# A change to a kernel

A Trainium2 kernel in raw Bass. Each change is traced through the code before it is run; then its result is given, and at the end why.

## The inputs

From the reference program:

~~~python
D_MODEL = 1024
BATCH = 1
SEQ = 1024
DEPTH = 2
GRID_W = 64
CTX_LEN = 256
HEAD_DIM = 64
BLOCK = 128
EPS = 1e-6
ROPE_BASE = 10000.0
DIFF_HEADS = 4
DIFF_V = 2 * HEAD_DIM
SWA_Q_HEADS = 8
SWA_KV_HEADS = 2
SWA_GROUP = SWA_Q_HEADS // SWA_KV_HEADS
WINDOW = 128
MLA_HEADS = 8
MLA_Q_LORA = 512
MLA_KV_LORA = 256
MLA_NOPE = 64
MLA_ROPE = 32
MLA_QK = MLA_NOPE + MLA_ROPE
MLA_V = 64
NA_HEADS = 8
NA_ROWS_MAX = 8
NA_COLS = 16
D_FF = 4 * D_MODEL
N_EVEN = (DEPTH + 1) // 2
N_ODD = DEPTH // 2
EVEN_SPLITS = (DIFF_HEADS * 2 * HEAD_DIM, DIFF_HEADS * 2 * HEAD_DIM, DIFF_HEADS * DIFF_V,
               SWA_Q_HEADS * HEAD_DIM, SWA_KV_HEADS * HEAD_DIM, SWA_KV_HEADS * HEAD_DIM)
ODD_SPLITS = (MLA_Q_LORA, MLA_KV_LORA, MLA_ROPE,
              NA_HEADS * HEAD_DIM, NA_HEADS * HEAD_DIM, NA_HEADS * HEAD_DIM)
EVEN_IN = sum(EVEN_SPLITS)
ODD_IN = sum(ODD_SPLITS)
MIX_OUT = DIFF_HEADS * DIFF_V + SWA_Q_HEADS * HEAD_DIM
kernel_name = 'hybrid_diffusion_prefix_trunk'
~~~

The reference program's inputs, by name, type and shape:

~~~text
x: float32 [1, 1024, 1024]
c: float32 [1, 1024]
ctx: float32 [1, 256, 1024]
c_ctx: float32 [1024]
ada_w: float32 [2, 1024, 6144]
ada_b: float32 [2, 6144]
norm1_g: float32 [2, 1024]
norm2_g: float32 [2, 1024]
w_out: float32 [2, 1024, 1024]
mlp_w1: float32 [2, 1024, 4096]
mlp_w2: float32 [2, 4096, 1024]
ev_w_in: float32 [1, 1024, 2304]
diff_q_g: float32 [1, 64]
diff_k_g: float32 [1, 64]
diff_lam: float32 [1, 4, 64]
diff_subln_g: float32 [1, 128]
swa_q_g: float32 [1, 64]
swa_k_g: float32 [1, 64]
swa_sink: float32 [1, 8]
od_w_in: float32 [1, 1024, 2336]
mla_qa_g: float32 [1, 512]
mla_kva_g: float32 [1, 256]
mla_wq_up: float32 [1, 512, 768]
mla_wkv_up: float32 [1, 256, 1024]
mla_q_g: float32 [1, 96]
mla_k_g: float32 [1, 96]
na_q_g: float32 [1, 64]
na_k_g: float32 [1, 64]
na_rpb: float32 [1, 8, 15, 31]
~~~

## The kernel

This version passes the check below. Parts that the changes do not touch are left out, as marked.

~~~python
from collections import namedtuple
from contextlib import ExitStack, contextmanager
import math
import numpy as np
import concourse.bass as bass
from concourse import mybir
ALU = mybir.AluOpType
ACT = mybir.ActivationFunctionType
AX = mybir.AxisListType
F32 = mybir.dt.float32
F32R = mybir.dt.float32r
P = 128
D_MODEL = 1024
KT = D_MODEL // P
SEQ = 1024
CTX = 256
TOK = SEQ + CTX
NT = TOK // P
LT = SEQ // P
GRID_W = 64
HD = 64
EPS = 1e-6
MASKED = -2.0 ** 100
DIFF_HEADS = 4
# ... lines 25 to 29 left out
NA_HEADS, NA_COLS, NA_ROWS = 8, 16, 8
# ... lines 31 to 48 left out
def shape_constants():
# ... lines 50 to 67 left out
    before, after = np.where(c >= q, 0, MASKED), np.where(c <= q, 0, MASKED)
# ... lines 69 to 75 left out
    first, last = np.zeros((2, P, P), np.float32)
# ... lines 77 to 84 left out
        def sb(name, shape, dt=F32):
            return st.enter_context(nc.sbuf_tensor(name, shape, dt))
# ... lines 87 to 89 left out
        self.ident = sb("ident_sb", [P, P])
# ... lines 91 to 105 left out
        self.mix = [dram(f"mix{i}", [TOK, D_MODEL]) for i in range(2)]
        self.bias = dram("rpb_bias", [GRID_W, NA_HEADS * RPB_R, GRID_W])
        self.biasT = dram("rpb_biasT", [GRID_W, RPB_R + 1, NA_HEADS, GRID_W])
def opening(k):
# ... lines 110 to 112 left out
    with phase(nc, "open", names) as s, ExitStack() as st:
        def sb(name, shape, dt=F32):
            return st.enter_context(nc.sbuf_tensor(name, shape, dt))
# ... lines 116 to 139 left out
        with nc.Block() as block:
            @block.sync
            def _(sp):
                sp.dma_start(k.ident[:], i["ident"]).then_inc(s.consts, 16)
# ... lines 144 to 159 left out
            def _(pe):
# ... lines 161 to 163 left out
                pe.transpose(k.ps[:, CB, 64:160], brows[:], k.ident[0:96, 0:96]).then_inc(s.rowsT, 1)
# ... lines 165 to 201 left out
            def _(act):
                act.wait_ge(s.cols, 2)
                nc.scalar.activation(tmp[:], cols[:, 0:16], ACT.Exp, scale=-1.0).then_inc(s.neg, 1)
# ... lines 205 to 223 left out
            def _(dve):
# ... lines 225 to 229 left out
                nc.vector.tensor_copy(k.identr[:], k.ident[:]).then_inc(s.ones, 1)
# ... lines 231 to 234 left out
                nc.vector.tensor_scalar(tmp[:], tmp[:], 1.0, None, ALU.add).then_inc(s.e1, 1)
# ... lines 236 to 238 left out
                nc.vector.tensor_tensor(sil[:], cols[:, 0:16], tmp[:], ALU.mult).then_inc(s.silu, 1)
# ... lines 240 to 244 left out
                def modulation(n):
# ... lines 246 to 251 left out
                    nc.vector.tensor_tensor(msum[:], part[:, :, 0:2], bcols[:, c:c + HF].unsqueeze(2).broadcast_to([P, HF, 2]),
                                            ALU.add).then_inc(s.m1, 1)
                    dve.wait_ge(s.m1, n + 1)
                    m = k.mods[:, l, j, f0:f0 + HF]
                    nc.vector.tensor_tensor(m, msum[:], part[:, :, 2:4], ALU.add).then_inc(s.modd, 1)
                    if j in (1, 4):
                        c = (16 if j == 1 else 32) + l * KT + f0
                        dve.wait_ge(s.modd, n + 1)
                        nc.vector.scalar_tensor_tensor(out=m, in0=m, scalar=1.0,
                                                       in1=cols[:, c:c + HF].unsqueeze(2).broadcast_to([P, HF, 2]),
                                                       op0=ALU.add, op1=ALU.mult).then_inc(s.m0, 1)
# ... lines 263 to 276 left out
def norm_stats(k, name, n_tok):
    nc = k.nc
    with phase(nc, name, "sq acc sum root") as s, ExitStack() as st:
# ... lines 280 to 282 left out
        with nc.Block() as block:
# ... lines 284 to 294 left out
            def _(dve):
                for f in range(KT):
# ... lines 297 to 299 left out
                    else:
                        dve.wait_ge(s.acc, f)
                        nc.vector.tensor_tensor(acc[:, 0:n_tok], acc[:, 0:n_tok], sq[:, f % 2, 0:n_tok],
                                                ALU.add).then_inc(s.acc, 1)
# ... lines 304 to 337 left out
def modulated(k, pool, s, h, modt, i, p, first):
# ... lines 339 to 344 left out
    nc.gpsimd.tensor_tensor(h[:], k.xT[:, :, q], k.rstd[:, q].unsqueeze(1).broadcast_to([P, KT, P]),
                            ALU.mult).then_inc(s.fbase, 1)
    pool.wait_ge(s.fbase, nth)
    pool.sem_inc(s.pooled, 1)
    nc.gpsimd.tensor_tensor(h[:], h[:], modt[:, tile, 0].squeeze(1).unsqueeze(2).broadcast_to([P, KT, P]),
                            ALU.mult).then_inc(s.fscale, 1)
    pool.wait_ge(s.fscale, nth)
    pool.sem_inc(s.pooled, 1)
    nc.gpsimd.tensor_tensor(h[:], h[:], modt[:, tile, 1].squeeze(1).unsqueeze(2).broadcast_to([P, KT, P]),
                            ALU.add).then_inc(s.fmod, 1)
class Unit:
    def __init__(self, c0, width, heads=0, gain=None, gain_scale=1.0, rope=False, dst=None, base=0, v=0, v_dst=None):
        self.c0, self.width, self.heads, self.gain, self.gain_scale = c0, width, heads, gain, gain_scale
        self.rope, self.dst, self.base, self.v, self.v_dst = rope, dst, base, v, v_dst
def project(k, name, layer, w_in, col0, n_cols, units):
# ... lines 360 to 370 left out
    with phase(nc, name, names) as s, ExitStack() as st:
        def sb(nm, shape, dt=F32):
            return st.enter_context(nc.sbuf_tensor(f"{name}_{nm}", shape, dt))
# ... lines 374 to 394 left out
        with nc.Block() as block:
            @block.sync
            def _(sp):
# ... lines 398 to 402 left out
                def store_heads(n, i, p):
# ... lines 404 to 406 left out
                    sp.dma_start(dst[:, :, bass.ds(at_tile(i, p) * P, P)], stage[:, n, 0:u.heads]).then_inc(
# ... lines 408 to 427 left out
            def _(pe):
# ... lines 429 to 446 left out
                def turn(n, i, p, free):
                    u = units[hu[n]]
                    pe.wait_ge(s.lo, done(i, p, HU, n))
                    if free:
                        pe.wait_ge(s.tc, done(i, p - 1, HU, n))
                    for x in range(u.heads):
                        mm = pe.transpose(k.ps[:, TB + 2 * n + x // 4, (x % 4) * P:(x % 4 + 1) * P],
                                          f32(qh[n][:, x].rearrange("p a d -> p (a d)")), k.ident[:])
                    mm.then_inc(s.tr, 1)
# ... lines 456 to 465 left out
            def _(act):
                def modulate(i, p):
# ... lines 468 to 471 left out
                    for f in range(KT):
                        a = nc.scalar.activation(h[:, f], h[:, f], ACT.Identity,
                                                 scale=modt[:, bass.ds(t, 1), 0, f],
                                                 bias=modt[:, bass.ds(t, 1), 1, f])
                    a.then_inc(s.fmod, 1)
                def squares(j, i, p, first):
# ... lines 478 to 481 left out
                    nc.scalar.activation(sq[:, 0:u.heads * HD], k.ps[:, j, 0:u.heads * HD], ACT.Square).then_inc(s.sq, 1)
# ... lines 483 to 485 left out
                def values(j, i, p, first):
                    u = units[j]
                    act.wait_ge(s.mm, done(i, p, U, j))
                    if not first:
                        act.wait_ge(v_stored(j, p), i * 16)
                    nc.scalar.copy(vst[vu.index(j)][:, p], k.ps[:, j, u.heads * HD:u.heads * HD + u.v]).then_inc(s.vc, 1)
                def stage_heads(n, i, p, free):
# ... lines 493 to 496 left out
                    nc.scalar.copy(stage[:, n, 0:u.heads],
                                   k.ps[:, TB + 2 * n:TB + 2 * n + 2].rearrange("p b (x q) -> p (b x) q", q=P)[:, 0:u.heads]).then_inc(s.tc, 1)
# ... lines 499 to 518 left out
            def _(dve):
# ... lines 520 to 526 left out
                for n, j in enumerate(hu):
                    if units[j].gain_scale != 1.0:
                        nc.vector.tensor_scalar(gain[n][:], gain[n][:], units[j].gain_scale, None, ALU.mult).then_inc(s.modt, 1)
                scaled = 2 + sum(1 for j in hu if units[j].gain_scale != 1.0)
                def base(i, p, first):
# ... lines 532 to 534 left out
                    nc.vector.tensor_tensor(h[:], k.xT[:, :, q], k.rstd[:, q].unsqueeze(1).broadcast_to([P, KT, P]),
                                            ALU.mult).then_inc(s.fbase, 1)
# ... lines 537 to 543 left out
                def heads(j, i, p, first):
# ... lines 545 to 551 left out
                    nc.vector.tensor_reduce(rs[:, 0:H], v3(sq), AX.X, ALU.add).then_inc(s.red, 1)
                    nc.vector.tensor_tensor(v3(y), v3(k.ps[:, j]), gain[n][:].unsqueeze(1).broadcast_to([P, H, HD]),
                                            ALU.mult).then_inc(s.y, 1)
# ... lines 555 to 558 left out
                    nc.vector.tensor_tensor(v3(y), v3(y), rs[:, 0:H].unsqueeze(2).broadcast_to([P, H, HD]),
                                            ALU.mult).then_inc(s.yn, 1)
                    dve.wait_ge(s.yn, me)
                    if ropes:
                        cos = rope[:, 0, bass.ds(at_tile(i, p), 1)].broadcast_to([P, H, HD])
                        nc.vector.tensor_tensor(v3(w_), v3(y), cos, ALU.mult).then_inc(s.w, 1)
                        dve.wait_ge(s.w, me)
                        dve.wait_ge(s.u, me)
                        nc.vector.tensor_tensor(y[:, 0:W], w_[:, 0:W], u_[:, 0:W], ALU.add).then_inc(s.yf, 1)
# ... lines 568 to 579 left out
                def pair(i, first, last):
                    for p in range(2):
                        more = not (last and p == 1)
                        if more:
                            base(i, p + 1, False)
                        for x, j in enumerate(hu):
                            heads(j, i, p, first)
                            if x == 0 and more:
# ... lines 588 to 590 left out
            def _(pool):
                if ropes:
                    def pair(i, first, last):
                        for p in range(2):
                            for n, j in enumerate(hu):
                                H = units[j].heads
# ... lines 597 to 599 left out
                                for b in range(2):
                                    ins = nc.gpsimd.tensor_tensor(v5(u_)[:, :, :, b], v5(y)[:, :, :, 1 - b],
                                                                  sin[:, :, :, b].broadcast_to([P, H, 2, HD // 4]), ALU.mult)
                                ins.then_inc(s.u, 1)
                    walk_pairs(pool, pair)
def project_low_rank(k, name, layer, w_in, col0, n_cols, rank, rank_gain, w_up, heads_gain, gain_scale, base, with_values):
# ... lines 606 to 612 left out
    with phase(nc, name, names) as s, ExitStack() as st:
        def sb(nm, shape, dt=F32):
            return st.enter_context(nc.sbuf_tensor(f"{name}_{nm}", shape, dt))
# ... lines 616 to 644 left out
        with nc.Block() as block:
# ... lines 646 to 672 left out
            def _(pe):
# ... lines 674 to 687 left out
                def turn_low(i, p, free):
# ... lines 689 to 691 left out
                    for a in range(2):
                        for f in range(RT):
                            mm = pe.transpose(k.ps[:, LB + a, f * P:(f + 1) * P], f32(lowc[:, a, f * P:(f + 1) * P]), k.ident[:])
                    mm.then_inc(s.at, 1)
                def up_products(i, p, free, first):
                    pe.wait_ge(s.atc, n1(i, p))
                    if free:
                        pe.wait_ge(s.y if not with_values else s.vc, n1(i, p - 1))
                    if first:
                        pe.wait_ge(s.ulo, RT)
                    for c0, n in UC:
                        for f in range(RT):
                            o, c = ups[:, c0:c0 + n], slice(c0, c0 + n)
                            pe.matmul(o, lowT[:, 0, f], uh[:, f, c], start=(f == 0), stop=False)
                            pe.matmul(o, lowT[:, 0, f], ul[:, f, c], start=False, stop=False)
                            mm = pe.matmul(o, lowT[:, 1, f], uh[:, f, c], start=False, stop=(f == RT - 1))
                    mm.then_inc(s.up, 1)
                def turn_heads(i, p, free):
                    pe.wait_ge(s.lo, n1(i, p))
                    for b in range(4):
                        if free or b >= 2:
                            pe.wait_ge(s.tc, batch(i, p, b - 2))
                        for x in range(4):
                            mm = pe.transpose(k.ps[0:D, TB + b % 2, x * P:(x + 1) * P],
                                              f32(qh[:, 2 * b + x // 2, x % 2]), k.ident[:])
                        mm.then_inc(s.tr, 1)
                products(0, 0, True)
                def pair(i, first, last):
                    for p in range(2):
# ... lines 721 to 729 stand in the diff
            def _(act):
                def low_rank(i, p, first):
                    act.wait_ge(s.mm, n1(i, p))
                    if with_values:
# ... lines 734 to 741 left out
                    nc.scalar.activation(lr[:], lsum[:], ACT.Sqrt, bias=k.eps[:], scale=1.0 / rank).then_inc(s.rl, 1)
# ... lines 743 to 747 left out
                def heads(i, p, first):
                    act.wait_ge(s.up, n1(i, p))
                    if with_values:
                        if not (first and p == 0):
                            act.wait_ge(s.lo, n1(i, p - 1))
                        if not first:
                            act.wait_ge(s.va0 if p == 0 else s.va1, i * 16)
                        up3 = ups.rearrange("p (h d) -> p h d", d=MLA_NOPE + MLA_V)
                        nc.scalar.copy(y[:, :, 0:MLA_NOPE], up3[:, :, 0:MLA_NOPE])
                        nc.scalar.copy(y[:, :, MLA_NOPE:D], kr[:, p:p + 1].broadcast_to([P, H, R])).then_inc(s.kn, 1)
                        nc.scalar.copy(vst[:, p].rearrange("p (h d) -> p h d", d=MLA_V), up3[:, :, MLA_NOPE:]).then_inc(s.vc, 1)
                        act.wait_ge(s.kn, n1(i, p))
                        if not (first and p == 0):
                            act.wait_ge(s.red, n1(i, p - 1))
                        nc.scalar.activation(sq[:], y[:], ACT.Square).then_inc(s.sqd, 1)
                    else:
# ... lines 764 to 769 stand in the diff
                    for b in range(4):
                        act.wait_ge(s.tr, batch(i, p, b))
                        if free:
                            act.wait_ge((s.qd0, s.qd1, s.qd2, s.qd3)[b], at_tile(i, p) * 16)
                        nc.scalar.copy(stage[:, b], k.ps[0:D, TB + b % 2].rearrange("p (x q) -> p x q", q=P)).then_inc(s.tc, 1)
                cut_hi(nc, act, s, raw, wh, KT, n_raw)
                for f in range(RT):
                    act.wait_ge(s.ur0 if f % 2 == 0 else s.ur1, 16 * (f // 2 + 1))
                    nc.scalar.copy(uh[:, f], uraw[:, f % 2]).then_inc(s.uhi, 1)
                low_rank(0, 0, True)
                def pair(i, first, last):
                    for p in range(2):
# ... lines 782 to 790 stand in the diff
            def _(dve):
                for w in range(2):
                    dst = modt[:, 0:LT, :, :] if w == 0 else modt[:, LT:NT, :, :]
                    n = LT if w == 0 else NT - LT
                    for c, part in ((0, 1), (1, 0)):
# ... lines 796 to 798 left out
                nc.vector.tensor_scalar(gain[:], gain[:], gain_scale, None, ALU.mult).then_inc(s.modt, 1)
# ... lines 800 to 806 left out
                def low_rank(i, p, first):
# ... lines 808 to 813 left out
                    nc.vector.scalar_tensor_tensor(out=low[:], in0=k.ps[:, IB[p % 2], 0:rank], scalar=lr[:, 0:1], in1=rgain[:],
                                                   op0=ALU.mult, op1=ALU.mult).then_inc(s.low, 1)
# ... lines 816 to 821 left out
                def heads(i, p, first):
                    me = n1(i, p)
                    dve.wait_ge(s.sqd, me)
                    nc.vector.tensor_reduce(rs[:], sq[:], AX.X, ALU.add).then_inc(s.red, 1)
# ... lines 826 to 828 left out
                    nc.vector.tensor_tensor(y[:], src, gain[:].unsqueeze(1).broadcast_to([P, H, D]), ALU.mult).then_inc(s.y, 1)
# ... lines 830 to 833 left out
                    nc.vector.tensor_tensor(y[:], y[:], rs[:].unsqueeze(2).broadcast_to([P, H, D]), ALU.mult).then_inc(s.yn, 1)
# ... lines 835 to 839 left out
                    nc.vector.tensor_tensor(w_[:], rot, rope[:, 0, t].broadcast_to([P, H, R]), ALU.mult).then_inc(s.w, 1)
                    v5 = lambda ap: ap.rearrange("p h (a b d) -> p h a b d", a=2, b=2)
                    sin = v5(rope[:, 1, t])
                    for b in range(2):
                        ins = nc.vector.tensor_tensor(v5(u_[:])[:, :, :, b], v5(rot)[:, :, :, 1 - b],
                                                      sin[:, :, :, b].broadcast_to([P, H, 2, R // 4]), ALU.mult)
# ... lines 846 to 848 left out
                    nc.vector.tensor_tensor(rot, w_[:], u_[:], ALU.add).then_inc(s.yf, 1)
# ... lines 850 to 864 left out
                def pair(i, first, last):
                    for p in range(2):
# ... lines 867 to 870 left out
                        heads(i, p, first)
# ... lines 872 to 882 left out
def bias_pad(k, rpb):
    nc = k.nc
    HR = NA_HEADS * RPB_R
    with phase(nc, "pad", "zero rows rowsR wide wideR turned bias") as s, ExitStack() as st:
        rows, rowsR = (st.enter_context(nc.sbuf_tensor(n, [HR, PADW + 1], F32)) for n in ("pad_rows", "pad_rowsR"))
# ... lines 888 to 894 left out
        with nc.Block() as block:
# ... lines 896 to 906 left out
            def _(sp):
# ... lines 908 to 914 left out
                sp.dma_start(k.bias.rearrange("c r k -> r c k"), falling(wide)).then_inc(s.bias, 16)
                sp.wait_ge(s.turned, 1)
                sp.dma_start(k.biasT[:, 0:RPB_R].rearrange("k r h c -> (r h) k c"), turned[:]).then_inc(s.bias, 16)
                sp.wait_ge(s.bias, 32)
class Piece:
    def __init__(self, q, runs, masks=(), bias=None):
        self.q, self.masks, self.bias = q, masks, bias
# ... lines 922 to 932 left out
        self.width = col
# ... lines 934 to 940 left out
def neighbour_pieces():
    out = []
    for q in range(LT):
# ... lines 944 to 946 left out
        out.append(Piece(q, [(SEQ, CTX), (rows[0] * GRID_W, n * GRID_W)],
                         bias=(rows[0] - 2 * q + NA_ROWS - 1, n, rows[1] > rows[0])))
# ... lines 949 to 957 left out
        self.block, self.key, self.q, self.n, self.first, self.last = block, key, q, n, first, last
# ... lines 959 to 970 left out
def attend(k, name, pieces, heads, load_head, parts, v_width, mix, mix_col, sink=None, bias=None):
    nc = k.nc
    NQ = len(pieces)
    PAIRS = heads // 2
    BANK = 512
    head_steps, head_blocks = steps_of_head(pieces)
    NS, NB = len(head_steps), len(head_blocks)
    V, NU, BLOCKS = 2 * NS, 2 * NQ, 2 * NB
# ... lines 979 to 999 left out
    with phase(nc, name, names) as s, ExitStack() as st:
        def sb(nm, shape, dt=F32):
            return st.enter_context(nc.sbuf_tensor(f"{name}_{nm}", shape, dt))
# ... lines 1003 to 1008 left out
        negmax = sb("nm", [P, BLOCKS, 4], F32R if sink is not None else F32)
# ... lines 1010 to 1026 left out
        def scores(x):
            return k.ps[:, RB + x % SB]
# ... lines 1029 to 1061 left out
        with nc.Block() as block:
            @block.sync
            def _(sp):
                if sink is not None:
                    sp.dma_start(mtab[:, 0:2], k.ins["wmask"]).then_inc(s.tab, 16)
                    sp.dma_start(mtab[:, 2:5], k.ins["wband"]).then_inc(s.tab, 16)
                    sp.dma_start(sinks[:], sink.unsqueeze(0).broadcast_to([P, heads])).then_inc(s.tab, 16)
# ... lines 1069 to 1072 left out
                def fetch(i, p, free):
# ... lines 1074 to 1077 left out
                    if free:
                        wait_then_store(sp, s.pv, (i - 1) * V + (p + 1) * NS, s.mk)
# ... lines 1080 to 1091 left out
                sp.wait_ge(s.st0, 16 * PAIRS)
                sp.wait_ge(s.st1, 16 * PAIRS)
            @block.tensor
            def _(pe):
# ... lines 1096 to 1098 left out
                def rough(i, u, free):
# ... lines 1100 to 1106 left out
                    for c, key, n in piece.mm:
                        more = [m for m in rough_added(p, piece) if c <= m[0] < c + n]
# ... lines 1109 to 1113 left out
                def score(i, x, first):
                    p, t = x // NS, head_steps[x % NS]
                    b = p * NB + t.block
                    q0, nq = head_blocks[t.block]
                    out = scores(x)[:, 0:t.n * P]
                    prods = ((0, 0), (1, 0), (0, 1)) if parts == "three" else ((0, 0), (1, 0))
                    if not (first and x < SB):
                        pe.wait_ge(s.ex, nth(i, x - SB))
                    for y, (kp, qp) in enumerate(prods):
                        pe.matmul(out, k_sb[:, p, kp, t.key * P:(t.key + 1) * P], q_sb[:, p, qp, t.q * P:(t.q + t.n) * P],
                                  start=(y == 0), stop=False)
                    for q, n, addend in added(p, t):
                        pe.matmul(scores(x)[:, (q - t.q) * P:(q - t.q + n) * P], k.identr[:], addend, start=False, stop=False)
                    if t.first:
                        pe.wait_ge(s.dg, unit_nth(i, p * NQ + q0 + nq - 1))
                    pe.matmul(out, k.onesr[:], diag[:, b, t.q - q0:t.q - q0 + t.n].rearrange("p e q -> p (e q)"),
                              start=False, stop=True).then_inc(s.S, 1)
                def values(i, x, first):
                    x = x % V
                    p, t = x // NS, head_steps[x % NS]
                    b = p * NB + t.block
                    q0 = head_blocks[t.block][0]
                    pe.wait_ge(s.ex, nth(i, x))
                    if t.first and not (first and b == 0):
                        pe.wait_ge(s.ocp, block_nth(i, b - 1))
                    pe.matmul(k.ps[0:v_width + 1, OB, (t.q - q0) * P:(t.q - q0 + t.n) * P], v_sb[:, p, t.key],
                              pt_sb[:, x % PT, 0:t.n * P], start=t.first, stop=t.last).then_inc(s.pv, 1)
                def turn(i, b, first):
                    pe.wait_ge(s.ocp, block_nth(i, b))
                    if not (first and b == 0):
                        pe.wait_ge(s.o, block_nth(i, b - 1))
                    for j in range(head_blocks[b % NB][1]):
                        mm = pe.transpose(k.ps[:, TB, j * P:j * P + v_width + 1], oT_sb[:, b % 2, j * P:(j + 1) * P],
                                          k.ident[0:v_width + 1, 0:v_width + 1])
                    mm.then_inc(s.oT, 1)
                def pair(i, first, last):
                    for x in range(V):
# ... lines 1151 to 1161 left out
                        if not (first and x < 2):
                            values(i - 1 if x < 2 else i, x - 2, first)
                walk(pe, PAIRS, pair)
                values(PAIRS - 1, V - 2, False)
                values(PAIRS - 1, V - 1, False)
                for b in after(3):
                    turn(PAIRS - 1, b, False)
            @block.scalar
            def _(act):
                def sink_exp(i, b):
                    act.wait_ge(s.sm, block_nth(i, b))
                    n = head_blocks[b % NB][1]
                    nc.scalar.activation(esink[:, b, 0:n], sinkm[:, b, 0:n], ACT.Exp).then_inc(s.es, 1)
                def exps(i, x, first):
                    t = head_steps[x % NS]
                    act.wait_ge(s.S, nth(i, x))
                    if not (first and x < PT):
                        act.wait_ge(s.pv, nth(i, x - PT))
                    nc.scalar.activation(pt_sb[:, x % PT, 0:t.n * P], scores(x)[:, 0:t.n * P], ACT.Exp).then_inc(s.ex, 1)
# ... lines 1181 to 1186 left out
                def pair(i, first, last):
                    for x in range(V):
                        if sink is not None and x in first_step:
                            sink_exp(i, first_step.index(x))
                        exps(i, x, first)
# ... lines 1192 to 1194 left out
                walk(act, PAIRS, pair)
                for b in after(2):
                    take_sums(PAIRS - 1, b, False)
            @block.vector
            def _(dve):
# ... lines 1200 to 1205 left out
                if bias is not None:
                    nc.vector.tensor_copy(rmask[:], mtab[:, 0:4]).then_inc(s.rt, 1)
                def head_bias(i, p, free):
# ... lines 1209 to 1211 left out
                    nc.vector.tensor_tensor(b_sb[:, p], raw[:, p], cmask[:].unsqueeze(1).broadcast_to([P, BR, GRID_W]), ALU.add)
                    nc.vector.tensor_tensor(rawT[:, p], rawT[:, p], cmaskT[:].unsqueeze(1).broadcast_to([P, ND, P]),
                                            ALU.add).then_inc(s.bh, 1)
# ... lines 1215 to 1218 left out
                def maximum(i, u, first):
                    p, q = u // NQ, u % NQ
                    b, j = p * NB + q // 4, q % 4
                    if bias is not None and q == 0:
                        head_bias(i, p, not first)
                    dve.wait_ge(s.R, unit_nth(i, u))
                    here, m = rough_scores()[:, 0:pieces[q].width], negmax[:, b, j:j + 1]
                    if sink is not None:
                        nc.vector.tensor_reduce(top[:, u % 2:u % 2 + 1], here, AX.X, ALU.max).then_inc(s.top, 1)
                        dve.wait_ge(s.top, unit_nth(i, u))
                        nc.vector.tensor_scalar(m, top[:, u % 2:u % 2 + 1], sinks[:, bass.ds(i * 2 + p, 1)], -1.0,
                                                ALU.max, ALU.mult).then_inc(s.nm, 1)
# ... lines 1231 to 1236 left out
                    nc.vector.tensor_scalar(diag[:, b, j], k.ident[:], f32(m), None, ALU.mult).then_inc(s.dg, 1)
                    n = head_blocks[b % NB][1]
                    if sink is not None and j == n - 1:
                        if not first:
                            dve.wait_ge(s.es, block_nth(i - 1, b))
                        nc.vector.tensor_scalar(sinkm[:, b, 0:n], f32(negmax[:, b, 0:n]), sinks[:, bass.ds(i * 2 + p, 1)], None,
                                                ALU.add).then_inc(s.sm, 1)
                def result(i, b, first):
                    p, (q0, n) = b // NB, head_blocks[b % NB]
                    me = block_nth(i, b)
                    turned = k.ps[:, TB].rearrange("p (j c) -> p j c", c=P)[:, 0:n]
                    dve.wait_ge(s.oT, me)
                    total = turned[:, :, v_width]
                    if sink is not None:
                        dve.wait_ge(s.es, me)
                        nc.vector.tensor_tensor(rowsum[:, 0:n], total, esink[:, b, 0:n], ALU.add).then_inc(s.ls, 1)
                        dve.wait_ge(s.ls, me)
                        total = rowsum[:, 0:n]
                    nc.vector.reciprocal(rowsum[:, 0:n], total).then_inc(s.ri, 1)
                    dve.wait_ge(s.ri, me)
                    if not first and b % NB == 0:
                        dve.wait_ge(s.st0 if p == 0 else s.st1, i * 16)
                    nc.vector.tensor_tensor(o_sb[:, p, q0:q0 + n], turned[:, :, 0:v_width],
                                            rowsum[:, 0:n].unsqueeze(2).broadcast_to([P, n, v_width]), ALU.mult).then_inc(s.o, 1)
                def pair(i, first, last):
                    for x in range(V):
# ... lines 1263 to 1269 left out
                        for n, b in blocks_at(x, 3):
                            if not (first and n):
                                result(i - n, b, first)
                walk(dve, PAIRS, pair)
                for b in after(3):
                    result(PAIRS - 1, b, False)
# ... lines 1276 to 1299 left out
def bias_loader(k):
    def load(sp, i, p, place, placeT, sem):
        first_row = (i * 2 + p) * RPB_R + 1
        for q in range(2):
            sp.dma_start(place[q * GRID_W:(q + 1) * GRID_W],
                         k.bias[:, bass.ds(first_row - q, 2 * NA_ROWS - 2)]).then_inc(sem, 16)
# ... lines 1306 to 1311 left out
def attend_diff(k, name, ins):
    nc = k.nc
    pieces = [Piece(q, [(0, TOK)]) for q in range(LT)] + [Piece(q, [(SEQ, CTX)]) for q in range(LT, NT)]
    NQ, V, PAIRS, DV = NT, 2 * NT, DIFF_HEADS // 2, 2 * HD
    names = "ld0 ld1 lam lp lr le l1 nl S mx ex r1 c mix T ev pv r0 o st0 st1"
    with phase(nc, name, names) as s, ExitStack() as st:
        def sb(nm, shape, dt=F32):
            return st.enter_context(nc.sbuf_tensor(f"{name}_{nm}", shape, dt))
# ... lines 1320 to 1326 stand in the diff
        r1, coef, r0 = sb("r1", [P, 2]), sb("c", [P, 2]), sb("r0", [P, 2])
        o_sb = sb("o", [P, 2, NQ, DV])
        lam4, lprod, lsum, nlam = sb("lam4", [P, 4, HD]), sb("lprod", [P, 2, HD]), sb("lsum", [P, 2]), sb("nlam", [P, 1])
        TB, OB = 6, 7
        def scores(b):
            return k.ps[:, 3 * b:3 * b + 3].rearrange("p b c -> p (b c)")
        def nth(i, v):
            return i * V + v + 1
        def map_nth(i, v, m):
            return (i * V + v) * 2 + m + 1
        def turns(v):
# ... lines 1338 to 1345 stand in the diff
                sp.dma_start(lam4[:], ins["diff_lam"][0].unsqueeze(0).broadcast_to([P, 4, HD])).then_inc(s.lam, 16)
                def fetch(i, p):
                    sem = s.ld0 if p == 0 else s.ld1
                    hd = i * 2 + p
                    for m in range(2):
# ... lines 1351 to 1358 left out
                for i in range(PAIRS):
                    for p in range(2):
                        sp.wait_ge(s.o, i * V + (p + 1) * NQ)
                        if i + 1 < PAIRS:
                            fetch(i + 1, p)
                        dst = k.mix[0].rearrange("(t p) d -> p t d", p=P)[:, :, (i * 2 + p) * DV:(i * 2 + p + 1) * DV]
                        sp.dma_start(dst, o_sb[:, p]).then_inc(s.st0 if p == 0 else s.st1, 16)
                sp.wait_ge(s.st0, 16 * PAIRS)
                sp.wait_ge(s.st1, 16 * PAIRS)
            @block.tensor
            def _(pe):
                def score(i, v, m):
                    i, v = i + v // V, v % V
                    p, u = v // NQ, pieces[v % NQ]
                    if v % NQ == 0 and m == 0:
                        pe.wait_ge(s.ld0 if p == 0 else s.ld1, (i + 1) * 16 * 11)
                    if i or v:
                        pe.wait_ge(s.ex, map_nth(i, v - 1, m))
                    for c, key, n in u.mm:
                        for x in range(2):
                            mm = pe.matmul(scores(m)[:, c:c + n], q_sb[:, p, m, u.q * P:(u.q + 1) * P],
                                           k_sb[:, p, m, x, key:key + n], start=(x == 0), stop=(x == 1))
                    mm.then_inc(s.S, 1)
                def turn(i, v, c):
                    if c == 0:
                        pe.wait_ge(s.mix, nth(i, v))
                    if i or v or c:
# ... lines 1386 to 1392 stand in the diff
                    nt = len(u.tiles)
                    pe.wait_ge(s.ev, turn_nth(i, v, c))
                    if c == 0 and (i or v):
                        pe.wait_ge(s.o, nth(i, v - 1))
                    for x in range(4 * c, min(4 * c + 4, nt)):
                        mm = pe.matmul(k.ps[:, OB, 0:DV], pt_sb[:, v % 2, x], v_sb[:, v // NQ, u.tiles[x][0]],
                                       start=(x == 0), stop=(x == nt - 1))
                    if c == turns(v) - 1:
# ... lines 1401 to 1419 stand in the diff
                nc.scalar.activation(lsum[:], lsum[:], ACT.Exp).then_inc(s.le, 1)
# ... lines 1421 to 1431 stand in the diff
                    if c == 0 and (i or v >= 2):
                        act.wait_ge(s.pv, nth(i, v - 2))
                    lo, hi = 4 * c, min(4 * c + 4, len(pieces[v % NQ].tiles))
                    nc.scalar.copy(pt_sb[:, v % 2, lo:hi],
# ... lines 1436 to 1451 stand in the diff
                nc.vector.tensor_tensor(lprod[:], lam4[:, 0:4:2], lam4[:, 1:4:2], ALU.mult).then_inc(s.lp, 1)
                dve.wait_ge(s.lp, 1)
                nc.vector.tensor_reduce(lsum[:], lprod[:], AX.X, ALU.add).then_inc(s.lr, 1)
                dve.wait_ge(s.le, 1)
                nc.vector.tensor_tensor(nlam[:], lsum[:, 1:2], lsum[:, 0:1], ALU.subtract).then_inc(s.l1, 1)
                dve.wait_ge(s.l1, 1)
                nc.vector.tensor_scalar(nlam[:], nlam[:], -LAM_INIT, None, ALU.add).then_inc(s.nl, 1)
                dve.wait_ge(s.nl, 1)
                def maxima(i, v, m):
                    i, v = i + v // V, v % V
                    dve.wait_ge(s.S, map_nth(i, v, m))
# ... lines 1463 to 1477 stand in the diff
                    dve.wait_ge(s.r0, nth(i, v))
                    dve.wait_ge(s.pv, nth(i, v))
                    if i and v % NQ == 0:
                        dve.wait_ge(s.st0 if p == 0 else s.st1, i * 16)
                    nc.vector.tensor_scalar(o_sb[:, p, v % NQ], k.ps[:, OB, 0:DV], r0[:, b:b + 1], None,
# ... lines 1483 to 1500 stand in the diff
    chunks = token_chunks(n_tok)
    SB = len(chunks)
    names = "in0 in1 in2 in3 g sqa red root ri ya yb T hi lo wr0 wr1 whi wlo mm x g2"
    with phase(nc, name, names) as s, ExitStack() as st:
        def sb(nm, shape, dt=F32):
            return st.enter_context(nc.sbuf_tensor(f"{name}_{nm}", shape, dt))
# ... lines 1507 to 1515 left out
        with nc.Block() as block:
            @block.sync
            def _(sp):
                if subln is not None:
                    sp.dma_start(gain[:], subln.unsqueeze(0).broadcast_to([P, P])).then_inc(s.g, 16)
                for t in range(nt):
                    if t >= RB:
                        sp.wait_ge(s.T, t - RB + 1)
                    sp.dma_start(rows[:, t % RB], k.mix[layer][t * P:(t + 1) * P]).then_inc(rows_in[t % RB], 16)
# ... lines 1525 to 1531 left out
            def _(pe):
                for t in range(nt):
# ... lines 1534 to 1539 left out
                    for f in range(KT):
                        mm = pe.transpose(k.ps[:, 2 * (t % 3) + f // 4, (f % 4) * P:(f % 4 + 1) * P],
                                          rows[:, t % RB, f * P:(f + 1) * P], k.ident[:])
# ... lines 1543 to 1558 left out
            def _(act):
                def roots(t):
                    act.wait_ge(rows_in[t % RB], 16 * (t // RB + 1))
                    if t:
                        act.wait_ge(s.red, t)
                    nc.scalar.activation(sq[:], rows[:, t % RB, 0:512], ACT.Square).then_inc(s.sqa, 1)
                    act.wait_ge(s.red, t + 1)
                    nc.scalar.activation(rs[:, t % 2], rs[:, t % 2], ACT.Sqrt, bias=k.eps[:], scale=1.0 / P).then_inc(s.root, 1)
                if subln is not None:
                    roots(0)
                for t in range(nt):
                    if subln is not None and t + 1 < nt:
                        roots(t + 1)
# ... lines 1572 to 1582 left out
            def _(dve):
                if subln is not None:
                    dve.wait_ge(s.g, 16)
                    nc.vector.tensor_scalar(gain[:], gain[:], 1.0 - LAM_INIT, None, ALU.mult).then_inc(s.ya, 1)
                    dve.wait_ge(s.ya, 1)
                def norm(t):
                    heads = lambda ap: ap.rearrange("p (h d) -> p h d", d=P)
                    r = rows[:, t % RB, 0:512]
                    dve.wait_ge(s.sqa, t + 1)
                    nc.vector.tensor_reduce(rs[:, t % 2], heads(sq[:]), AX.X, ALU.add).then_inc(s.red, 1)
# ... lines 1593 to 1595 left out
                    nc.vector.tensor_tensor(heads(r), heads(r), rs[:, t % 2].unsqueeze(2).broadcast_to([P, DIFF_HEADS, P]),
                                            ALU.mult).then_inc(s.ya, 1)
                    dve.wait_ge(s.ya, t + 2)
                    nc.vector.tensor_tensor(heads(r), heads(r), gain[:].unsqueeze(1).broadcast_to([P, DIFF_HEADS, P]),
                                            ALU.mult).then_inc(s.yb, 1)
# ... lines 1601 to 1614 left out
                def add(i, p):
                    dve.wait_ge(s.mm, i * 2 + p + 1)
                    add_gated(k, dve, layer, 2, i * 2 + p, SB * p, n_tok).then_inc(s.x, 1)
                def pair(i, first, last):
# ... lines 1619 to 1621 left out
                    add(i, 0)
                    if not last:
                        cut(i + 1, 0)
                    add(i, 1)
                walk(dve, KT // 2, pair)
def add_gated(k, dve, layer, gate, n, bank, n_tok):
    for w, a, b in ((0, 0, SEQ), (1, SEQ, n_tok)):
        if b > a:
            x = k.xT[:, bass.ds(n, 1), a:b].squeeze(1)
            ps = k.ps[:, bank:bank + (n_tok + 511) // 512].rearrange("p b c -> p (b c)")[:, a:b]
            ins = k.nc.vector.scalar_tensor_tensor(out=x, in0=ps, scalar=k.mods[:, layer, gate, bass.ds(n, 1), w], in1=x,
                                                   op0=ALU.mult, op1=ALU.add)
    return ins
def mlp(k, name, layer, n_tok, w1, w2):
# ... lines 1636 to 1640 left out
    with phase(nc, name, names) as s, ExitStack() as st:
        def sb(nm, shape, dt=F32):
            return st.enter_context(nc.sbuf_tensor(f"{name}_{nm}", shape, dt))
# ... lines 1644 to 1657 left out
        with nc.Block() as block:
# ... lines 1659 to 1668 left out
            def _(pe):
                def unit(c, e, first):
                    pe.wait_ge(s.wlo, nth(c, e))
                    if not (first and e < 2):
                        b = (e - 2) % U
                        n = c - 1 if e < 2 else c
                        if b < F:
                            pe.wait_ge(s.relu, n * F + b + 1)
                        else:
                            pe.wait_ge(s.x, n * KT + b - F + 1)
                    wh, wl, nf = places(e)
                    mh, ml = (hh, hl) if e < F else (gh, gl)
                    for f in range(nf):
                        if first and e == 0:
                            pe.wait_ge(s.h, (f + 1) * SB)
                        if e == F:
                            pe.wait_ge(s.g, c * F + f + 1)
                        for x, (w, m) in enumerate(((wh, mh), (wh, ml), (wl, mh))):
                            for b, (c0, n) in enumerate(chunks):
                                mm = pe.matmul(k.ps[:, SB * (e % 2) + b, 0:n], w[:, e % 2, f], m[:, f, c0:c0 + n],
                                               start=(f == 0 and x == 0), stop=(f == nf - 1 and x == 2))
                    mm.then_inc(s.mm, 1)
# ... lines 1691 to 1695 left out
            def _(act):
# ... lines 1697 to 1703 left out
                for f in range(KT):
                    for c, (c0, n) in enumerate(chunks):
                        act.wait_ge(s.f, f * SB + c + 1)
                        w, here = (1 if c0 >= SEQ else 0), g[:, c0:c0 + n]
                        nc.scalar.activation(here, here, ACT.Identity, scale=k.mods[:, layer, 4, f, w:w + 1],
                                             bias=k.mods[:, layer, 3, f, w:w + 1]).then_inc(s.fm, 1)
# ... lines 1710 to 1723 left out
            def _(dve):
# ... lines 1725 to 1736 left out
                def chunk(c, first, last):
                    for e in range(U):
# ... lines 1739 to 1742 left out
                        if e < F:
                            me = c * F + e + 1
                            dve.wait_ge(s.relu, me)
                            nc.vector.tensor_tensor(g[:], g[:], g[:], ALU.mult).then_inc(s.sq, 1)
# ... lines 1747 to 1755 left out
            def _(pool):
                for f in range(KT):
                    for c, (c0, n) in enumerate(chunks):
                        if f:
                            pool.wait_ge(s.h, (f - 1) * SB + c + 1)
                        nc.gpsimd.tensor_tensor(g[:, c0:c0 + n], k.xT[:, f, c0:c0 + n], k.rstd[:, c0:c0 + n],
                                                ALU.mult).then_inc(s.f, 1)
def closing(k):
    nc = k.nc
    with phase(nc, "close", "T cp0 cp1 st0 st1") as s, ExitStack() as st:
        rows = st.enter_context(nc.sbuf_tensor("out_rows", [P, 2, D_MODEL], F32))
# ... lines 1767 to 1855 left out
~~~

## The check

Each version is built for the chip and then run in the instruction-level simulator with its race detector on. The run must end, and the outputs must be finite and agree with the reference within bounds. A version can fail by a data race, a semaphore race, a deadlock, NaN or inf, wrong values, a read of memory that it has not written, or a refusal by the build. The simulator fills memory that was never written with NaN and refuses most reads of bytes that still belong to an earlier tile. The race detector takes semaphore waits and drains, with what follows from them, as order. Queue order serves between TensorE's matmuls and transposes, except in the row-tile case below; on another engine it does not order a compute instruction's write after an earlier compute instruction's read, whatever the distance. It also counts as data races, when nothing orders them, two engines on one PSUM bank and 32-partition quadrant, reads included; two matmuls from different row tiles of one tiling mode into one bank and quadrant; and two Pool instructions in which different Q7 cores both read or both write the same 16 partitions, the cores being counted from each operand's start partition. A wait on an engine's compute instruction covers its earlier compute instructions. Most reads of SBUF or PSUM bytes last written under another tensor's name are refused, padding included.

## Change 1, to the kernel above

~~~diff
--- before.py
+++ after.py
@@ -721,9 +721,9 @@
                         turn_low(i, p, not (first and p == 0))
                         if not (last and p == 1):
                             products(i, p + 1, first)
+                        up_products(i, p, not (first and p == 0), first and p == 0)
                         if not (first and p == 0):
                             turn_heads(i, p - 1, not (first and p == 1))
-                        up_products(i, p, not (first and p == 0), first and p == 0)
                 walk_pairs(pe, pair)
                 turn_heads(NT // 2 - 1, 1, True)
             @block.scalar
@@ -764,6 +764,7 @@
                         if not (first and p == 0):
                             act.wait_ge(s.red, n1(i, p - 1))
                         nc.scalar.activation(sq[:], ups[:, 0:H * D].rearrange("p (h d) -> p h d", d=D), ACT.Square).then_inc(s.sqd, 1)
+                def roots(i, p):
                     act.wait_ge(s.red, n1(i, p))
                     nc.scalar.activation(rs[:], rs[:], ACT.Sqrt, bias=k.eps[:], scale=1.0 / D).then_inc(s.root, 1)
                 def stage_heads(i, p, free):
@@ -782,9 +783,11 @@
                         stage_low(i, p, not (first and p == 0))
                         if not (last and p == 1):
                             low_rank(i, p + 1, first)
+                        heads(i, p, first)
+                        roots(i, p)
                         if not (first and p == 0):
                             stage_heads(i, p - 1, not (first and p == 1))
-                        heads(i, p, first)
+                        roots(i, p)
                 walk_pairs(act, pair)
                 stage_heads(NT // 2 - 1, 1, True)
             @block.vector
@@ -1320,7 +1323,7 @@
         q_sb = sb("q", [P, 2, 2, TOK], F32R)
         k_sb = sb("k", [P, 2, 2, 2, TOK], F32R)
         v_sb = sb("v", [P, 2, NT, DV])
-        e_sb = sb("e", [P, 2, 2, TOK])
+        e_sb = sb("e", [P, 3, 2, TOK])
         pt_sb = sb("pt", [P, 2, NT, P])
         negmax = sb("nm", [P, 2, 2])
         rowsum = sb("ls", [P, 4, 2])
@@ -1338,8 +1341,11 @@
             return -(-len(pieces[v % NQ].tiles) // 4)
         def turn_nth(i, v, c):
             return i * sum(turns(x) for x in range(V)) + sum(turns(x) for x in range(v)) + c + 1
-        def before(i, v):
-            return (i, v - 1) if v else (i - 1, V - 1)
+        N = PAIRS * V
+        def unit(n):
+            return n // V, n % V
+        def exp_place(i, v):
+            return (i * V + v) % 3
         with nc.Block() as block:
             @block.sync
             def _(sp):
@@ -1386,7 +1392,7 @@
                         pe.wait_ge(s.ev, turn_nth(i, v, c) - 1)
                     for x in range(4 * c, min(4 * c + 4, len(pieces[v % NQ].tiles))):
                         mm = pe.transpose(k.ps[:, TB, (x - 4 * c) * P:(x - 4 * c + 1) * P],
-                                          e_sb[:, v % 2, 0, x * P:(x + 1) * P], k.ident[:])
+                                          e_sb[:, exp_place(i, v), 0, x * P:(x + 1) * P], k.ident[:])
                     mm.then_inc(s.T, 1)
                 def values(i, v, c):
                     u = pieces[v % NQ]
@@ -1401,19 +1407,19 @@
                         mm.then_inc(s.pv, 1)
                 score(0, 0, 0)
                 score(0, 0, 1)
-                for i in range(PAIRS):
-                    for v in range(V):
-                        if (i, v) != (PAIRS - 1, V - 1):
-                            score(i, v + 1, 0)
-                            score(i, v + 1, 1)
-                        for c in range(turns(v)):
-                            turn(i, v, c)
-                            if c:
-                                values(i, v, c - 1)
-                            elif i or v:
-                                j, w = before(i, v)
-                                values(j, w, turns(w) - 1)
-                values(PAIRS - 1, V - 1, turns(V - 1) - 1)
+                score(0, 1, 0)
+                for n in range(N):
+                    if n + 1 < N:
+                        score(*unit(n + 1), 1)
+                    turn(*unit(n), 0)
+                    if n:
+                        values(*unit(n - 1), turns((n - 1) % V) - 1)
+                    if n + 2 < N:
+                        score(*unit(n + 2), 0)
+                    for c in range(1, turns(n % V)):
+                        turn(*unit(n), c)
+                        values(*unit(n), c - 1)
+                values(*unit(N - 1), turns(V - 1) - 1)
             @block.scalar
             def _(act):
                 act.wait_ge(s.lr, 1)
@@ -1421,11 +1427,11 @@
                 def exps(i, v, m):
                     i, v = i + v // V, v % V
                     act.wait_ge(s.mx, map_nth(i, v, m))
-                    if m == 0 and (i or v >= 2):
-                        j, x = (i, v - 2) if v >= 2 else (i - 1, V + v - 2)
+                    if m == 0 and (i or v >= 3):
+                        j, x = unit(i * V + v - 3)
                         act.wait_ge(s.T, turn_nth(j, x, turns(x) - 1))
                     w = pieces[v % NQ].width
-                    nc.scalar.activation(e_sb[:, v % 2, m, 0:w], scores(m)[:, 0:w], ACT.Exp, bias=negmax[:, v % 2, m:m + 1],
+                    nc.scalar.activation(e_sb[:, exp_place(i, v), m, 0:w], scores(m)[:, 0:w], ACT.Exp, bias=negmax[:, v % 2, m:m + 1],
                                          accum_out=rowsum[:, v % 4, m:m + 1]).then_inc(s.ex, 1)
                 def evacuate(i, v, c):
                     act.wait_ge(s.T, turn_nth(i, v, c))
@@ -1436,16 +1442,17 @@
                                    k.ps[:, TB, 0:(hi - lo) * P].rearrange("p (t q) -> p t q", q=P)).then_inc(s.ev, 1)
                 exps(0, 0, 0)
                 exps(0, 0, 1)
-                for i in range(PAIRS):
-                    for v in range(V):
-                        more = (i, v) != (PAIRS - 1, V - 1)
-                        if more:
-                            exps(i, v + 1, 0)
-                        evacuate(i, v, 0)
-                        if more:
-                            exps(i, v + 1, 1)
-                        for c in range(1, turns(v)):
-                            evacuate(i, v, c)
+                exps(0, 1, 0)
+                for n in range(N):
+                    evacuate(*unit(n), 0)
+                    if n + 1 < N:
+                        exps(*unit(n + 1), 1)
+                    for c in range(1, turns(n % V)):
+                        evacuate(*unit(n), c)
+                        if c == 1 and n + 2 < N:
+                            exps(*unit(n + 2), 0)
+                    if turns(n % V) == 1 and n + 2 < N:
+                        exps(*unit(n + 2), 0)
             @block.vector
             def _(dve):
                 dve.wait_ge(s.lam, 16)
@@ -1463,15 +1470,15 @@
                     nc.vector.tensor_reduce(negmax[:, v % 2, m:m + 1], scores(m)[:, 0:pieces[v % NQ].width], AX.X, ALU.max,
                                             negate=True).then_inc(s.mx, 1)
                 def mixed(i, v):
-                    b, w = v % 2, pieces[v % NQ].width
+                    b, e, w = v % 2, exp_place(i, v), pieces[v % NQ].width
                     dve.wait_ge(s.ex, map_nth(i, v, 1))
                     nc.vector.reciprocal(r1[:, b:b + 1], rowsum[:, v % 4, 1:2]).then_inc(s.r1, 1)
                     dve.wait_ge(s.r1, nth(i, v))
                     nc.vector.tensor_scalar(coef[:, b:b + 1], rowsum[:, v % 4, 0:1], r1[:, b:b + 1], nlam[:, 0:1],
                                             ALU.mult, ALU.mult).then_inc(s.c, 1)
                     dve.wait_ge(s.c, nth(i, v))
-                    nc.vector.scalar_tensor_tensor(out=e_sb[:, b, 0, 0:w], in0=e_sb[:, b, 1, 0:w], scalar=coef[:, b:b + 1],
-                                                   in1=e_sb[:, b, 0, 0:w], op0=ALU.mult, op1=ALU.add).then_inc(s.mix, 1)
+                    nc.vector.scalar_tensor_tensor(out=e_sb[:, e, 0, 0:w], in0=e_sb[:, e, 1, 0:w], scalar=coef[:, b:b + 1],
+                                                   in1=e_sb[:, e, 0, 0:w], op0=ALU.mult, op1=ALU.add).then_inc(s.mix, 1)
                 def result(i, v):
                     b, p = v % 2, v // NQ
                     nc.vector.reciprocal(r0[:, b:b + 1], rowsum[:, v % 4, 0:1]).then_inc(s.r0, 1)
@@ -1483,18 +1490,18 @@
                                             ALU.mult).then_inc(s.o, 1)
                 maxima(0, 0, 0)
                 maxima(0, 0, 1)
+                maxima(0, 1, 0)
                 mixed(0, 0)
-                for i in range(PAIRS):
-                    for v in range(V):
-                        more = (i, v) != (PAIRS - 1, V - 1)
-                        if more:
-                            maxima(i, v + 1, 0)
-                            maxima(i, v + 1, 1)
-                        if i or v:
-                            result(*before(i, v))
-                        if more:
-                            mixed(i + (v + 1) // V, (v + 1) % V)
-                result(PAIRS - 1, V - 1)
+                for n in range(N):
+                    if n + 1 < N:
+                        maxima(*unit(n + 1), 1)
+                    if n:
+                        result(*unit(n - 1))
+                    if n + 2 < N:
+                        maxima(*unit(n + 2), 0)
+                    if n + 1 < N:
+                        mixed(*unit(n + 1))
+                result(*unit(N - 1))
 def out_project(k, name, layer, n_tok, w_out, subln=None):
     nc = k.nc
     nt = n_tok // P
~~~

### Trace

1. The diff, in order.
   - PE walk of `project_low_rank`: `up_products(i, p)` now precedes `turn_heads(i, p - 1)`.
   - Scalar `heads`: its last two lines (wait `s.red`, Sqrt on `rs`, increment of `s.root`) become `roots(i, p)`.
   - Scalar walk: now `heads`, `roots`, optional `stage_heads(i, p - 1)`, `roots`.
   - `attend_diff`: `e_sb` grows from two to three slots; `unit`, `exp_place` and `N` are new.
   - PE `turn` reads `e_sb` by `exp_place`; the PE walk is flat, with `score(n + 2, 0)` issued early.
   - Scalar `exps` waits on `s.T` of unit n - 3; its walk is flat.
   - Vector `mixed` uses slot `e`; its walk is flat with `maxima(n + 2, 0)`.

2. Does PE moving `up_products` ahead make a cycle? It waits `s.atc` for (i, p), given by scalar `stage_low`, which precedes everything moved. It also waits `s.y` or `s.vc` of the previous unit. `s.vc` comes from scalar `heads(p - 1)`, in the previous trip. The Vector product giving `s.y` reads `src` in `ups` and needs no later turn on the printed lines. `turn_heads(p - 1)` then waits `s.lo` and `s.tc`. Scalar reaches `stage_heads(p - 1)` after `s.up` and `s.red` of p, both available by then. No cycle shows in the printed lines.

3. Scalar `roots`, first trip i=0, p=0. `heads(0, 0)` posts `s.sqd` = 1. Vector runs `nc.vector.tensor_reduce(rs[:], sq[:], AX.X, ALU.add).then_inc(s.red, 1)`, giving red = 1. `roots(0, 0)` waits `s.red` >= 1 and runs `nc.scalar.activation(rs[:], rs[:], ACT.Sqrt, ...).then_inc(s.root, 1)`. `stage_heads` is skipped, as `first and p == 0`. Then `roots(0, 0)` is called again: red >= 1 already holds, and a second Sqrt reads and writes the same `rs`.

4. Does a line order the second Sqrt after the first? Its only wait is `act.wait_ge(s.red, n1(i, p))`, already met, and met by an increment that precedes the first Sqrt. There is no wait on `s.root` in `roots`. The Trainium skill's VectorE page (two things called DRAIN) reports a ScalarE accumulator output read stale by the next op with no semaphore, so queue position does not make the first result visible to the second. The second instruction's read and write of `rs` are unordered after the first write.

5. And Vector? Between the reduce and `nc.vector.tensor_tensor(y[:], y[:], rs[:]...)` the lines 830 to 833 are left out; they should hold the root wait and the reciprocal. Whatever count they wait for, the printed product reads `rs` in the unit. If the count is `me`, the first Sqrt of unit 1 releases Vector at root = 1 while the second Sqrt is still rewriting `rs`. At unit 2 root already stands at 2 from unit 1, so the wait holds before unit 2's own Sqrt has run at all. In a middle trip, say i=1, p=0, `stage_heads(0, 1)` stands between the two Sqrts; its waits are on `s.tr` and the stores, and concern unit p - 1, so they do not hold back Vector's access to `rs` for the current unit. The last trip has the same pair. So `rs` is also shared across two engines without order, and it would hold a double root as well.

6. `attend_diff` runs in the even layer, thus earlier, so it must be checked for an earlier failure. Counts first: scalar order is (0,0), (0,1), (1,0), (1,1), (2,0), (2,1), and PE scores and Vector maxima follow the same order. `map_nth` = 2n + m + 1 therefore still names the right increments. PAIRS=2, V=20, N=40; at n=39 no lookahead is issued, and at n=38 only `(39, 1)` is.

7. Slots of `e_sb`. `exps(n + 2, 0)` writes slot (n + 2) % 3, last used by unit n - 1, and waits the last turn of unit n - 1 in `s.T`. For n=1 it writes unit 3 into slot 0 after the last turn of unit 0. For n=37 it writes unit 39 into slot 0 after unit 36. `exps(n + 1, 1)` overwrites the m=1 half of unit n - 2, whose reader `mixed(n - 2)` precedes `maxima(n + 1, 1)` on Vector, and the latter's `s.mx` is waited. Closed.

8. Small buffers. `negmax[v % 2, 0]` for n + 2 is written after `s.S` of n + 2, and PE had waited `s.ex` of (n + 1, 0), which covers exps(n, 0). `rowsum[v % 4]` for n + 2 was last read by `result(n - 2)`, before `maxima(n + 2, 0)` on Vector. `coef` of n + 1 reuses that of n - 1: `s.ex` of (n + 1, 1) follows the wait on T(n, 0), which follows PE's wait on `s.mix` of n. These close.

9. Deadlock in the flat walks? At n=0 PE runs score(1,1), turn(0,0), score(2,0), turns 1 and 2 with values 0 and 1. Scalar runs evacuate(0,0), exps(1,1), evacuate(0,1), exps(2,0), evacuate(0,2). Vector runs maxima(1,1), maxima(2,0), mixed(1). Each wait has its giver earlier in its own or another queue. At n=1 PE's values(0,2) gives pv=1, result(0) gives o=1, and values(1,0) then passes. For units 8 and 9 `turns` is 1; exps(n + 2, 0) is issued by the trailing `if`. Score(20,0) at n=18 needs fetch(1,0), released by `s.o` >= 10; score(30,0) at n=28 needs `s.o` >= 20. No cycle.

10. Banks: scores(0) in 0 to 2, scores(1) in 3 to 5, TB=6, OB=7, all unchanged and guarded by `s.ex`, `s.ev` and `s.o`. The growth of `e_sb` is 10 KiB per partition; the large tensors of the phase come to about 120 KiB, and `xT` adds 40, far below the roughly 208 KiB the Trainium skill's SBUF page gives as usable.

11. Weighing. The attention part holds. The duplicated `roots(i, p)` leaves two Sqrt instructions and Vector's use of `rs` unordered on every unit, starting with the first, where the two stand back to back. Wrong values would follow, but the detector should meet the unordered access first. The forecast is a data race on `rs` in `project_low_rank`.

Verdict before the run: it fails with a data race (chance of passing: 2 in 100).

### Result

The version failed with a data race.

~~~text
RaceCondition: Single-core race (core 0)
READ(pq_rsh) without proper synchronization with prior op WRITE(pq_rsh) which is Activation instruction #998, but this READ is only synchronized with Activation instructions through #997.
Prior Instruction I-14433 : ACT Activation wait:S[pq_red]>=1 out=[dt.float32@pq_rsh_set:[[8, 128], [1, 8]]] in=[dt.float32@pq_rsh_set:[[8, 128], [1, 8]], dt.float32@eps_sb_set:[[1, 128], [1, 1]], 0.010416666666666666, 0] func=ActivationFunctionType.Sqrt  update:S[pq_root]++1
Current Instruction I-14435 : ACT Activation wait:S[pq_red]>=1 out=[dt.float32@pq_rsh_set:[[8, 128], [1, 8]]] in=[dt.float32@pq_rsh_set:[[8, 128], [1, 8]], dt.float32@eps_sb_set:[[1, 128], [1, 1]], 0.010416666666666666, 0] func=ActivationFunctionType.Sqrt  update:S[pq_root]++1
~~~

## Trying a fix

Steps 3 and 4 found this: I-14433 and I-14435 are the two Sqrt calls on `pq_rsh`, both waiting only `pq_red` >= 1; the second is synchronized through #997, not #998. Keep one `roots(i, p)` per unit, the later one, so `s.root` still follows `stage_heads(i, p - 1)`.

~~~diff
--- before.py
+++ after.py
@@ -785,5 +785,4 @@
                             low_rank(i, p + 1, first)
                         heads(i, p, first)
-                        roots(i, p)
                         if not (first and p == 0):
                             stage_heads(i, p - 1, not (first and p == 1))
~~~

One Sqrt per unit makes `s.root` count units again and leaves `rs` a single Activation write. `stage_heads(i, p - 1)` needs turns of the earlier unit, which do not need the current root, so no cycle shows. The residual risk is a left-out Vector or SP wait that relied on the old order of `up_products` and `turn_heads`; the attention part recounts cleanly. A pass is likely. Chance of passing: 86 in 100.

The patched version passed the check.

The run confirms that one `roots(i, p)` per unit passes in the simulator; the patched version was not run on a chip. The patch cures the fault and adds no order. It gives up nothing the change set out to do: the split, the earlier `up_products` and the attention pipeline stay. No printed line repeats the slip. The forecast's risk about Vector and SP waits was a guess at left-out lines.

## Why change 1 failed

By the check's rule, waits and drains, with what follows from them, count as order, and between two compute instructions outside TensorE queue order alone does not. Before the change `heads` ended in a single Sqrt per unit behind its wait on `s.red`, so no second one could follow.

A chip would likely be harmed too: `s.root` rises twice per unit, so a later wait counting one per unit is met early, or a second root is applied. That Vector wait is left out.

The trace in hindsight. The forecast was right, by the real cause: steps 3 and 4 decided it. One claim is false: step 11 calls the two Sqrt instructions unordered on every unit. After the first unit `stage_heads(i, p - 1)` stands between them, and its wait on `s.tr` for b=2 follows PE's wait on `s.tc` of its own b=0 copy, which comes after the first Sqrt in the scalar queue, so that chain orders the pair. Only the first unit's pair is unordered; what step 5 says of Vector's use of `rs` is not touched by this. Step 4's support is thin: the measurement it cites concerns an accumulator output used as the next op's `scale` operand, a narrower case than a plain tensor read, and it stands on that page in the later warning on same-engine reads after writes, not in the one on two things called DRAIN; the message settles the point. Step 5 rested on the left-out Vector lines, with its "If the count is `me`". Step 2 spoke only for printed lines, and step 10's "about 120 KiB" was a partial sum. The patched version keeps the `up_products` move and the attention pipeline, so the result settles those doubts for the simulator only. The second hazard named, Vector using `rs` while a second Sqrt runs, is gone from the patched version.

To carry over. When a helper is split out so that its call can be moved later in a walk, count its calls per unit and check that the old call is gone; an in-place activation called twice behind one already met wait, with nothing between the calls that orders them, races with itself.
